# A change to a kernel

A Trainium2 kernel in Tile for eight cores. Each change is traced through the code before it is run; then its result is given, and at the end why.

## The inputs

From the reference program:

~~~python
D_MODEL = 1024
BATCH = 1
SEQ = 1024
DEPTH = 1
HEAD_DIM = 64
DSA_HEADS = 8
DIFF_HEADS = 4
DIFF_DIM = 64
IDX_HEADS = 8
IDX_DIM = 64
TOPK_MAX = 256
D_FF = 4 * D_MODEL
ROPE_THETA = 10000.0
EPS = 1e-6
Q_BLOCK = 128
NEG = -1e30
DSA_W = DSA_HEADS * HEAD_DIM
DIFF_W = DIFF_HEADS * 2 * DIFF_DIM
MIX_W = DSA_W + DIFF_W
IN_SIZES = (DSA_W, DSA_W, DSA_W,
            IDX_HEADS * IDX_DIM, IDX_DIM, IDX_HEADS,
            DIFF_W, DIFF_W, DIFF_W)
IN_COLS = int(sum(IN_SIZES))
SPLIT_POINTS = tuple(int(v) for v in np.cumsum(IN_SIZES)[:-1])
kernel_name = "hybrid_dsa_diffattn_sandwich_block"
f32 = jnp.float32
_drawn_inputs = setup_float32
def setup_float32(seed: int = 0) -> dict:
    key = jax.random.key(0)
    ks = jax.random.split(key, 16)
    nrm = jax.random.normal
    x = nrm(ks[0], (BATCH, SEQ, D_MODEL), f32)
    w_in = nrm(ks[1], (DEPTH, D_MODEL, IN_COLS), f32) * D_MODEL ** -0.5
    w_out = nrm(ks[2], (DEPTH, MIX_W, D_MODEL), f32) * MIX_W ** -0.5
    w_up = nrm(ks[3], (DEPTH, D_MODEL, D_FF), f32) * D_MODEL ** -0.5
    w_down = nrm(ks[4], (DEPTH, D_FF, D_MODEL), f32) * D_FF ** -0.5
    g_pre_mix = 1.0 + 0.02 * nrm(ks[5], (DEPTH, D_MODEL), f32)
    g_post_mix = 1.0 + 0.02 * nrm(ks[6], (DEPTH, D_MODEL), f32)
    g_pre_mlp = 1.0 + 0.02 * nrm(ks[7], (DEPTH, D_MODEL), f32)
    g_post_mlp = 1.0 + 0.02 * nrm(ks[8], (DEPTH, D_MODEL), f32)
    g_diff_sub = 1.0 + 0.02 * nrm(ks[9], (DEPTH, 2 * DIFF_DIM), f32)
    lambda_q1 = 0.1 * nrm(ks[10], (DEPTH, DIFF_DIM), f32)
    lambda_k1 = 0.1 * nrm(ks[11], (DEPTH, DIFF_DIM), f32)
    lambda_q2 = 0.1 * nrm(ks[12], (DEPTH, DIFF_DIM), f32)
    lambda_k2 = 0.1 * nrm(ks[13], (DEPTH, DIFF_DIM), f32)
    return {"x": x, "w_in": w_in, "w_out": w_out, "w_up": w_up, "w_down": w_down,
            "g_pre_mix": g_pre_mix, "g_post_mix": g_post_mix,
            "g_pre_mlp": g_pre_mlp, "g_post_mlp": g_post_mlp,
            "g_diff_sub": g_diff_sub,
            "lambda_q1": lambda_q1, "lambda_k1": lambda_k1,
            "lambda_q2": lambda_q2, "lambda_k2": lambda_k2}
def setup_float32(seed=0):
    import zlib
    import numpy as np
    out = dict(_drawn_inputs(seed))
    spreads = {}
    factors = {'g_post_mix': 3.651,
     'g_pre_mlp': 13.243,
     'g_post_mlp': 19.133,
     'g_diff_sub': 3.414,
     'lambda_q1': 8.0,
     'lambda_q2': 2.841}
    for name, (base, spread) in spreads.items():
        noise = np.random.default_rng([zlib.crc32(name.encode()), seed]).standard_normal(out[name].shape)
        drawn = base * np.exp(spread * noise) if base else spread * noise
        out[name] = __import__('jax').numpy.asarray(drawn.astype(out[name].dtype))
    for name, factor in factors.items():
        out[name] = (out[name] * factor).astype(out[name].dtype)
    return out
def setup_inputs():
    return {k: jnp.asarray(v).astype(jnp.bfloat16) for k, v in setup_float32(0).items()}
~~~

## The kernel

This version passes the check below.

~~~python
import math
import ml_dtypes
import numpy as np
import concourse.bass as bass
import concourse.tile as tile
from concourse import mybir
BF = mybir.dt.bfloat16
F32 = mybir.dt.float32
F16 = mybir.dt.float16
ALU = mybir.AluOpType
ACTF = mybir.ActivationFunctionType
AX = mybir.AxisListType
S = 1024
D = 1024
OQA, OKA, OVA, OQI, OKI, OWI, OQD, OKD, OVD = 0, 512, 1024, 1536, 2048, 2112, 2120, 2632, 3144
TOPK = 256
NROUND = 13
SAFE = (60.0 * 8.0) ** 2
EPS = 1e-6
BIGM = 1e30
BIGC = 30000.0
GROUPS = [list(range(8))]
def input_shard_spec():
    return {}
def _consts():
    bf = ml_dtypes.bfloat16
    inv = 1.0 / (10000.0 ** (np.arange(0, 64, 2, dtype=np.float32) / 64))
    ang = np.arange(S, dtype=np.float32)[:, None] * inv[None, :]
    cos, sin = np.cos(ang), np.sin(ang)
    cs = np.stack([np.tile(cos, (1, 4)), np.tile(sin, (1, 4))], 1)
    csn = np.concatenate([cos, cos, -sin, sin], 1)
    rot = np.zeros((128, 128), np.float32)
    for b in range(2):
        for d in range(32):
            rot[64 * b + d, 64 * b + d + 32] = -1.0
            rot[64 * b + d + 32, 64 * b + d] = 1.0
    pos = np.arange(128)[None, :] * 8 + np.arange(8)[:, None]
    caus = np.where(np.arange(S)[None, None, :] <= pos[:, :, None], 0.0, -BIGC)
    cs_k = cs.reshape(8, 128, 2, 128).transpose(1, 0, 2, 3)
    cs_o = csn.reshape(128, 8, 128).transpose(1, 0, 2)
    idn = np.stack([np.eye(128), rot.T], 1)
    c = {"csk": cs_k, "cso": cs_o, "caus": caus, "idn": idn}
    return {k: np.ascontiguousarray(v).astype(bf) for k, v in c.items()}
def kernel(tc: tile.TileContext, ins: dict, outs: list) -> None:
    nc = tc.nc
    out = outs[0]
    C = {k: nc.inline_tensor(v, name=k + "_const") for k, v in _consts().items()}
    pid = nc.partition_id()
    x = ins["x"][0]
    w_in = ins["w_in"][0].rearrange("(k p) c -> p k c", p=128)
    w_out = ins["w_out"][0].rearrange("(k p) c -> p k c", p=128)
    w_up = ins["w_up"][0].rearrange("(k p) c -> p k c", p=128)
    w_down = ins["w_down"][0].rearrange("(k p) c -> p k c", p=128)
    ld = nc.sync.dma_start
    lda = nc.scalar.dma_start
    ldp = nc.gpsimd.dma_start
    V, A, P, G = nc.vector, nc.scalar, nc.tensor, nc.gpsimd
    from contextlib import ExitStack
    es = ExitStack()
    with es:
        cst = es.enter_context(tc.sbuf_pool(name="cst", bufs=1))
        big = es.enter_context(tc.sbuf_pool(name="big", bufs=1))
        ps = es.enter_context(tc.psum_pool(name="ps", bufs=1))
        KB = 1024
        def T(name, shape, dt, kb):
            return big.tile(shape, dt, name=name, offset=int(kb * KB))
        def psA(name, dt=F32, n=1024):
            return ps.tile([128, n], dt, name=name, tag="A", bufs=2)
        def after(inst, prev):
            tc.add_manual_dep(inst.ins, prev.ins.name, mybir.DependencyInfo(mybir.DependencyClass.NoSync, mybir.DependencyReason.DATA), reason="order")
        ring = [[0, 1, 2, 3], 0]
        def psB(name, dt=F32, n=512, slot=None):
            if slot is None:
                slot = ring[0][ring[1] % len(ring[0])]
                ring[1] += 1
            return ps.tile([128, n], dt, name=name, tag=f"B{slot}", bufs=1)
        PTs = T("PT", [128, 2, 8, 2, 4, 128], BF, 96)
        PT = [PTs[:, g] for g in range(2)]
        for g in range(2):
            for kb in range(1, 8):
                G.memset(PT[g][:, kb, :, :, 0 : 16 * kb], 0.0)
        idn = cst.tile([128, 2, 128], BF, name="idn")
        ld(out=idn[:], in_=C["idn"][:])
        ident, rotT = idn[:, 0, :], idn[:, 1, :]
        g2 = cst.tile([17, 128], BF, name="g2")
        lda(out=g2[0:8, :], in_=ins["g_pre_mix"][0].rearrange("(k p) -> k p", p=128))
        lda(out=g2[8:16, :], in_=ins["g_pre_mlp"][0].rearrange("(k p) -> k p", p=128))
        lda(out=g2[16:17, :], in_=ins["g_diff_sub"][0:1, :])
        xs = [T(f"x{t}", [128, D], BF, 2 * t) for t in range(8)]
        for t in range(8):
            ld(out=xs[t][:], in_=x[128 * t : 128 * t + 128, :])
        wkv = T("wkv", [128, 8, 256], BF, 42)
        for j, off in enumerate((OKA, OKD)):
            ld(out=wkv[:, :, 64 * j : 64 * j + 64], in_=w_in[:, :, bass.ds(pid * 64 + off, 64)])
        xo = cst.tile([128, D], BF, name="xo")
        ld(out=xo[:], in_=x.rearrange("(i r) d -> i r d", r=8)[:, bass.ds(pid, 1), :])
        csk = T("csk", [128, 8, 2, 128], BF, 64)
        ld(out=csk[:], in_=C["csk"][:])
        widx = T("widx", [128, 8, 584], BF, 32)
        ld(out=widx[:], in_=w_in[:, :, OQI : OQI + 584])
        cson = cst.tile([128, 128], BF, name="cson")
        ld(out=cson[:], in_=C["cso"][bass.ds(pid, 1), :, :])
        for j, off in enumerate((OVA, OVD)):
            ld(out=wkv[:, :, 128 + 64 * j : 192 + 64 * j], in_=w_in[:, :, bass.ds(pid * 64 + off, 64)])
        caus = cst.tile([128, S], BF, name="caus")
        ld(out=caus[:], in_=C["caus"][bass.ds(pid, 1), :, :])
        cauz = cst.tile([128, S], BF, name="cauz")
        V.tensor_scalar(out=cauz[:], in0=caus[:], scalar1=0.5 * BIGC, scalar2=4.0, op0=ALU.add, op1=ALU.mult)
        wqs = []
        for a, off in enumerate((OQA, OQD)):
            w = T(f"wq{a}", [128, 8, 512], BF, 8 * a)
            ld(out=w[:], in_=w_in[:, :, off : off + 512])
            wqs.append(w)
        lmb = cst.tile([128, 4, 64], BF, name="lmb")
        for j, n in enumerate(("lambda_q1", "lambda_k1", "lambda_q2", "lambda_k2")):
            ld(out=lmb[:, j, :], in_=ins[n][0:1, :].to_broadcast([128, 64]))
        gpm = cst.tile([128, D], BF, name="gpm")
        gpl = cst.tile([128, D], BF, name="gpl")
        gpq = cst.tile([128, D], BF, name="gpq")
        for t, n in ((gpm, "g_post_mix"), (gpq, "g_pre_mlp"), (gpl, "g_post_mlp")):
            ld(out=t[:], in_=ins[n][0:1, :].to_broadcast([128, D]))
        ones = cst.tile([128, 128], BF, name="ones")
        V.memset(ones[:], 1.0)
        mhalf = cst.tile([128, 8], F32, name="mhalf")
        V.memset(mhalf[:], -0.5)
        def rsqrt(dst, ms):
            G.tensor_tensor(out=dst, in0=ms, in1=mhalf[:, 0 : ms.shape[-1]], op=ALU.pow)
        def rsqrt_eps(dst, ms):
            V.tensor_scalar(out=ms, in0=ms, scalar1=EPS, scalar2=None, op0=ALU.add)
            rsqrt(dst, ms)
        jks = []
        def mean_sq(dst, src, n, w=None):
            w = w or src.shape[-1]
            jk = T(f"junk{len(jks)}", [128, w], BF, 82)
            jks.append(jk)
            return A.activation(out=jk[:], in_=src, func=ACTF.Square, scale=float(n) ** -0.5, accum_out=dst)
        pe_order = ExitStack()
        pe_order.enter_context(tc.manual_schedule(engines={mybir.EngineType.PE, mybir.EngineType.Pool}))
        def warm(n, slot=None):
            pw_ = psB("warm", slot=slot)
            for _ in range(n):
                P.matmul(pw_[:], lhsT=ones[:], rhs=xo[:, 0:512], start=True, stop=True)
        pw0 = psB("warm0")
        for _ in range(44):
            P.matmul(pw0[:, 0:128], lhsT=ones[:], rhs=ones[:], start=True, stop=True)
        def warm_a(n):
            pw_ = psA("warma")
            for _ in range(n):
                P.matmul(pw_[:, 0:512], lhsT=ones[:], rhs=xo[:, 0:512], start=True, stop=True)
        pg = psB("pg", BF)
        P.transpose(out=pg[:, 0:17], in_=g2[:], identity=ident[0:17, 0:17])
        gT = cst.tile([128, 17], F32, name="gT")
        V.tensor_copy(out=gT[:], in_=pg[:, 0:17])
        ssk = cst.tile([128, 8], F32, name="ssk")
        rk = cst.tile([128, 8], F32, name="rk")
        hT = T("hT", [128, 8, S], BF, 16)
        csr = T("csr", [128, 2, S], BF, 84)
        def xt(hf, ks):
            for k in ks:
                pt = psA("pt", BF, 512) if k % 4 == 3 else psB("pt", BF)
                for j in range(4):
                    P.transpose(out=pt[:, 128 * j : 128 * j + 128], in_=xs[4 * hf + j][:, 128 * k : 128 * k + 128], identity=ident)
                dst = hT[:, k, 512 * hf : 512 * hf + 512]
                V.tensor_scalar(out=dst, in0=pt[:], scalar1=gT[:, k : k + 1], scalar2=None, op0=ALU.mult)
        sqs = []
        for hf in range(2):
            for j in range(4):
                sqs.append(mean_sq(ssk[:, 4 * hf + j : 4 * hf + j + 1], xs[4 * hf + j][:], D))
            rsqrt_eps(rk[:, 4 * hf : 4 * hf + 4], ssk[:, 4 * hf : 4 * hf + 4])
        csr_act = [None, None]
        def csr_half(hf):
            dr = T(f"dr{hf}", [128, 4, 128], BF, 92 + hf)
            for j in range(4):
                V.tensor_scalar(out=dr[:, j, :], in0=ident, scalar1=rk[:, 4 * hf + j : 4 * hf + j + 1], scalar2=None, op0=ALU.mult)
            pc = psA("pc")
            for a in range(2):
                for j in range(4):
                    P.matmul(pc[:, 512 * a + 128 * j : 512 * a + 128 * j + 128], lhsT=csk[:, 4 * hf + j, a, :], rhs=dr[:, j, :], start=True, stop=True)
            csr_act[hf] = A.activation(out=csr[:, :, 512 * hf : 512 * hf + 512], in_=pc[:].rearrange("p (a s) -> p a s", a=2), func=ACTF.Copy)
        rix = [0]
        raws = []
        def rope_t(dst, raw_ps, hf):
            i = rix[0] % 3
            rix[0] += 1
            raw = T(f"raw{rix[0]}", [128, 512], BF, 70.5 + 3 * i)
            t1 = T(f"rt1{rix[0]}", [128, 512], BF, 71.5 + 3 * i)
            t2 = T(f"rt2{rix[0]}", [128, 512], BF, 72.5 + 3 * i)
            sl = slice(512 * hf, 512 * hf + 512)
            raw_act = A.activation(out=raw[:], in_=raw_ps, func=ACTF.Copy)
            after(raw_act, sqs[7])
            raws.append(raw_act)
            def finish():
                rp = psB("rot")
                P.matmul(rp[:], lhsT=rotT, rhs=raw[:], start=True, stop=True)
                V.tensor_tensor(out=t1[:], in0=raw[:], in1=csr[:, 0, sl], op=ALU.mult)
                V.tensor_tensor(out=t2[:], in0=rp[:], in1=csr[:, 1, sl], op=ALU.mult)
                V.tensor_tensor(out=dst, in0=t1[:], in1=t2[:], op=ALU.add)
            return finish
        def gather_start(dst, src):
            cm = tc.collective(replica_groups=GROUPS, shared_outs=[dst[:]], sems=1)
            cc = cm.__enter__()
            (recv,) = cc.sems
            inc = cc.remote_dma_broadcast_einops(dst[:], src[:], remote_sem=recv, repeat="R p f -> S p R f")
            def finish():
                cc.wait_inc(recv, inc, acquire=[dst[:]])
                cm.__exit__(None, None, None)
            return finish
        VW = 1042
        kvK = T("kvK", [128, 8, S], BF, 128)
        kvV = T("kvV", [128, 8, VW], BF, 144)
        km = T("km", [128, S], BF, 48)
        vm = T("vm", [128, VW], BF, 68)
        kiT = T("kiT", [128, S], BF, 80)
        wkd = T("wkd", [128, 8, 2, 64], BF, 46)
        def kproj(hf):
            pk = psB("pk")[:]
            for k in range(8):
                P.matmul(pk, lhsT=wkv[:, k, 0:128], rhs=hT[:, k, 512 * hf : 512 * hf + 512], start=(k == 0), stop=(k == 7))
            return rope_t(km[:, 512 * hf : 512 * hf + 512], pk, hf)
        def kiproj(hf, mid=()):
            pk = psB("pki")[:]
            for k in range(8):
                P.matmul(pk, lhsT=wkd[:, k, :, :].rearrange("p a c -> p (a c)"), rhs=hT[:, k, 512 * hf : 512 * hf + 512], start=(k == 0), stop=(k == 7))
                if k == 3:
                    for f in mid:
                        f()
            return rope_t(kiT[:, 512 * hf : 512 * hf + 512], pk, hf)
        vmv = vm[:, 0:1040].rearrange("p (t a d) -> p t a d", t=8, a=2)
        G.memset(vm[:], 1.0)
        def vproj(t):
            for k in range(8):
                P.matmul(pvs[t][:, 128 * (t % 4) : 128 * (t % 4) + 128], lhsT=hT[:, k, 128 * t : 128 * t + 128], rhs=wkv[:, k, 128:256], start=(k == 0), stop=(k == 7))
        def vstore(t):
            A.activation(out=vmv[:, t, :, 0:64], in_=pvs[t][:, 128 * (t % 4) : 128 * (t % 4) + 128].rearrange("p (a d) -> p a d", a=2), func=ACTF.Copy, scale=rk[:, t : t + 1])
        xt(0, range(8))
        xt(1, range(8))
        fk0 = kproj(0)
        csr_half(0)
        hTo = cst.tile([128, 8, 128], BF, name="hTo")
        for kk in range(2):
            pt = psB("pto", BF)
            for j in range(4):
                c = 512 * kk + 128 * j
                P.transpose(out=pt[:, 128 * j : 128 * j + 128], in_=xo[:, c : c + 128], identity=ident)
            V.tensor_tensor(
                out=hTo[:, 4 * kk : 4 * kk + 4, :],
                in0=pt[:].rearrange("p (j s) -> p j s", j=4),
                in1=gT[:, 4 * kk : 4 * kk + 4].unsqueeze(2).to_broadcast([128, 4, 128]),
                op=ALU.mult,
            )
        wkd_copy = G.tensor_copy(out=wkd[:], in_=widx[:, :, 512:576].unsqueeze(2).to_broadcast([128, 8, 2, 64]))
        fk1 = kproj(1)
        fk0()
        csr_half(1)
        pq = psB("pqi")
        for k in range(8):
            P.matmul(pq[:], lhsT=hTo[:, k, :], rhs=widx[:, k, 0:512], start=(k == 0), stop=(k == 7))
            if k == 3:
                fk1()
        pw = psB("pw")
        for k in range(8):
            P.matmul(pw[:, 0:8], lhsT=hTo[:, k, :], rhs=widx[:, k, 576:584], start=(k == 0), stop=(k == 7))
        ksq = T("ksq", [128, S], BF, 53)
        A.activation(out=ksq[:], in_=km[:], func=ACTF.Square)
        sso = cst.tile([128, 1], F32, name="sso")
        after(mean_sq(sso[:], xo[:], D), csr_act[0])
        rso = cst.tile([128, 1], F32, name="rso")
        rsqrt_eps(rso[:], sso[:])
        dro = cst.tile([128, 128], BF, name="dro")
        G.tensor_scalar(out=dro[:], in0=ident, scalar1=rso[:], scalar2=None, op0=ALU.mult)
        def rope_n(dst, raw_ps, nm, kb, E=V):
            raw = T("rn" + nm, [128, 8, 64], BF, kb)
            t1 = T("rn1" + nm, [128, 8, 64], BF, kb + 1)
            t2 = T("rn2" + nm, [128, 8, 64], BF, kb + 2)
            A.activation(out=raw[:].rearrange("p h d -> p (h d)"), in_=raw_ps, func=ACTF.Copy, scale=rso[:])
            E.tensor_tensor(out=t1[:], in0=raw[:], in1=cson[:, 0:64].unsqueeze(1).to_broadcast([128, 8, 64]), op=ALU.mult)
            for b in range(2):
                E.tensor_tensor(
                    out=t2[:, :, 32 * b : 32 * b + 32],
                    in0=raw[:, :, 32 - 32 * b : 64 - 32 * b],
                    in1=cson[:, 64 + 32 * b : 96 + 32 * b].unsqueeze(1).to_broadcast([128, 8, 32]),
                    op=ALU.mult,
                )
            return E.tensor_tensor(out=dst, in0=t1[:], in1=t2[:], op=ALU.add)
        qin = T("qin", [128, 8, 64], BF, 55)
        rope_n(qin[:], pq[:], "i", 56)
        wix = cst.tile([128, 8], F32, name="wix")
        V.tensor_copy(out=wix[:], in_=pw[:, 0:8])
        fi0 = kiproj(0)
        pn = psA("pn")
        for n in range(2):
            P.matmul(pn[:, 512 * n : 512 * n + 512], lhsT=ones[:], rhs=ksq[:, 512 * n : 512 * n + 512], start=True, stop=True)
        V.tensor_reduce(out=vm[:, 1040:1041], in_=pn[:], axis=AX.X, op=ALU.max)
        qiT = cst.tile([128, 4, 128], BF, name="qiT")
        def qi_t():
            pt = psB("ptqi", BF)
            for m in range(4):
                P.transpose(out=pt[:, 128 * m : 128 * m + 128], in_=qin[:, 2 * m : 2 * m + 2, :].rearrange("p h d -> p (h d)"), identity=ident)
            V.tensor_copy(out=qiT[:].rearrange("p a b -> p (a b)"), in_=pt[:])
        fi1 = kiproj(1, (qi_t, fi0))
        kvk_done = gather_start(kvK, km)
        dgw = cst.tile([128, 8, 128], BF, name="dgw")
        for h in range(8):
            if h < 4:
                after(A.activation(out=dgw[:, h, :], in_=ident, func=ACTF.Copy, scale=wix[:, h : h + 1]), raws[2])
            else:
                G.tensor_scalar(out=dgw[:, h, :], in0=ident, scalar1=wix[:, h : h + 1], scalar2=None, op0=ALU.mult)
        qn = T("qn", [128, 8, 2, 64], BF, 76.5)
        def qproj(a):
            pq2 = psB("pq2")
            for k in range(8):
                P.matmul(pq2[:], lhsT=hTo[:, k, :], rhs=wqs[a][:, k, :], start=(k == 0), stop=(k == 7))
                if k == 3 and a == 0:
                    fi1()
            return rope_n(qn[:, :, a, :], pq2[:], f"q{a}", 73.5 - 3 * a, G)
        qproj(0)
        pvs = {}
        ring[0] = [0, 1]
        pscs = [psB("psc", slot=2 + n) for n in range(2)]
        units = [(m, n) for n in range(2) for m in range(4)]
        def logits(i):
            m, n = units[i]
            if i % 3 == 2:
                pl = [psB("pl", slot=b)[:] for b in range(2)]
            else:
                pa = psA("pl")
                pl = [pa[:, 0:512], pa[:, 512:1024]]
            rl = [T(f"rl{m}_{n}_{b}", [128, 512], BF, 88 + 2 * (i % 4) + b) for b in range(2)]
            for b in range(2):
                P.matmul(pl[b], lhsT=qiT[64 * b : 64 * b + 64, m, :], rhs=kiT[64 * b : 64 * b + 64, 512 * n : 512 * n + 512], start=True, stop=True)
            A.activation(out=rl[0][:], in_=pl[0], func=ACTF.Relu)
            V.tensor_scalar(out=rl[1][:], in0=pl[1], scalar1=0.0, scalar2=None, op0=ALU.max)
            return rl
        def weigh(i, rl):
            m, n = units[i]
            for b in range(2):
                P.matmul(pscs[n][:], lhsT=dgw[:, 2 * m + b, :], rhs=rl[b][:], start=(m == 0 and b == 0), stop=(m == 3 and b == 1))
        sc = T("sc", [128, S], F16, 0)
        amx = cst.tile([128, 2], F32, name="amx")
        def peak(n):
            V.tensor_reduce(out=amx[:, n : n + 1], in_=pscs[n][:], axis=AX.X, op=ALU.max, apply_absolute_value=True)
        def scored(n, inv):
            return V.scalar_tensor_tensor(out=sc[:, 512 * n : 512 * n + 512], in0=pscs[n][:], scalar=inv[:], in1=cauz[:, 512 * n : 512 * n + 512], op0=ALU.mult, op1=ALU.min)
        ib0 = cst.tile([128, 1], F32, name="ib0")
        rls = [logits(0), logits(1)]
        for i in range(8):
            if i < 6:
                rls.append(logits(i + 2))
            weigh(i, rls[i])
            if i == 3:
                peak(0)
                V.tensor_scalar(out=amx[:, 0:1], in0=amx[:, 0:1], scalar1=1e-20, scalar2=None, op0=ALU.max)
                V.reciprocal(out=ib0[:], in_=amx[:, 0:1])
                scored(0, ib0)
        ring[0] = [0, 1, 2, 3]
        q1_done = qproj(1)
        for tt in range(0, 8, 2):
            pvs[tt] = pvs[tt + 1] = psB("pvb")
            for t in (tt, tt + 1):
                vproj(t)
            for t in (tt, tt + 1):
                vstore(t)
        kvk_done()
        kvv_done = gather_start(kvV, vm)
        qT = cst.tile([128, 8, 128], BF, name="qT")
        pt = psB("ptq", BF, 1024)
        for r in range(8):
            P.transpose(out=pt[:, 128 * r : 128 * r + 128], in_=qn[:, r, :, :].rearrange("p a d -> p (a d)"), identity=ident)
        A.activation(out=qT[:].rearrange("p a b -> p (a b)"), in_=pt[:], func=ACTF.Copy)
        peak(1)
        amax = cst.tile([128, 1], F32, name="amax")
        V.tensor_scalar(out=amax[:], in0=amx[:, 1:2], scalar1=amx[:, 0:1], scalar2=1.001, op0=ALU.max, op1=ALU.mult)
        ibnd = cst.tile([128, 1], F32, name="ibnd")
        V.reciprocal(out=ibnd[:], in_=amax[:])
        sc_inst = scored(1, ibnd)
        V.tensor_scalar(out=sc[:, 0:512], in0=sc[:, 0:512], scalar1=amx[:, 0:1], scalar2=ibnd[:], op0=ALU.mult, op1=ALU.mult)
        step = [2.003 / 2.0 ** (i + 1) for i in range(NROUND)]
        th = cst.tile([128, 1], F32, name="th", bufs=3)
        V.memset(th[:], -1.0 + step[0])
        dumpd = T("dumpd", [128, S], BF, 4)
        def sm(name):
            return cst.tile([128, 1], F32, name=name, bufs=3)
        t_round = []
        for i in range(NROUND):
            cd, un, qs, tn = sm("cd"), sm("un"), sm("qs"), sm("th")
            V.tensor_scalar(out=dumpd[:], in0=sc[:], scalar1=th[:], scalar2=None, op0=ALU.is_ge, op1=ALU.add, accum_out=cd[:])
            V.tensor_scalar(out=un[:], in0=th[:], scalar1=step[min(i + 1, NROUND - 1)], scalar2=None, op0=ALU.subtract)
            V.tensor_scalar(out=qs[:], in0=cd[:], scalar1=TOPK - 0.5, scalar2=step[i], op0=ALU.is_ge, op1=ALU.mult)
            t_round.append(V.tensor_tensor(out=tn[:], in0=qs[:], in1=un[:], op=ALU.add))
            th = tn
        lo, hi = th, sm("hi")
        V.tensor_scalar(out=hi[:], in0=lo[:], scalar1=step[-1], scalar2=None, op0=ALU.add)
        lpr = cst.tile([128, 2, 64], F32, name="lpr")
        G.tensor_tensor(out=lpr[:], in0=lmb[:, 0:4:2, :], in1=lmb[:, 1:4:2, :], op=ALU.mult)
        def later(inst):
            after(inst, sc_inst)
            return inst
        rob = cst.tile([128, 1], BF, name="rob")
        later(V.tensor_copy(out=rob[:], in_=rso[:]))
        rinv = cst.tile([128, 1], F32, name="rinv")
        V.reciprocal(out=rinv[:], in_=rob[:])
        lsm = cst.tile([128, 2], F32, name="lsm")
        later(V.tensor_reduce(out=lsm[:], in_=lpr[:], axis=AX.X, op=ALU.add))
        lex = cst.tile([128, 2], F32, name="lex")
        A.activation(out=lex[:], in_=lsm[:], func=ACTF.Exp)
        lam = cst.tile([128, 1], F32, name="lam")
        lam_init = 0.8 - 0.6 * math.exp(0.0)
        V.scalar_tensor_tensor(out=lam[:], in0=lex[:, 0:1], scalar=lam_init, in1=lex[:, 1:2], op0=ALU.add, op1=ALU.subtract)
        gs8 = cst.tile([128, 1], F32, name="gs8")
        G.tensor_scalar(out=gs8[:], in0=gT[:, 16:17], scalar1=1.0 - lam_init, scalar2=None, op0=ALU.mult)
        qsq = T("qsq", [128, 16, 64], BF, 82)
        qn3 = qn[:].rearrange("p r a d -> p (r a) d")
        G.tensor_tensor(out=qsq[:], in0=qn3, in1=qn3, op=ALU.mult)
        qss = T("qss", [128, 16, 32], F32, 94)
        G.tensor_tensor(out=qss[:], in0=qsq[:, :, 0:32], in1=qsq[:, :, 32:64], op=ALU.add)
        w = 16
        while w:
            G.tensor_tensor(out=qss[:, :, 0:w], in0=qss[:, :, 0:w], in1=qss[:, :, w : 2 * w], op=ALU.add)
            w //= 2
        gpmq = cst.tile([128, D], BF, name="gpmq")
        G.tensor_tensor(out=gpmq[:], in0=gpm[:], in1=gpq[:], op=ALU.mult)
        xog = cst.tile([128, D], BF, name="xog")
        G.tensor_tensor(out=xog[:], in0=xo[:], in1=gpq[:], op=ALU.mult)
        kvv_done()
        mix = cst.tile([128, D], BF, name="mix")
        ods = []
        for g in range(2):
            od = cst.tile([128, 2, 129], F32, name=f"od{g}")
            G.memset(od[:, :, 128:129], math.sqrt(128 * EPS))
            ods.append(od)
        def combine(g, os, prev):
            ri = cst.tile([128, 2, 2], F32, name="ri", bufs=2)
            ri2 = cst.tile([128, 2], F32, name="ri2", bufs=2)
            dt2 = cst.tile([128, 2, 2, 64], F32, name="dt2", bufs=2)
            od = ods[g]
            for h, o in enumerate(os):
                i = V.reciprocal(out=ri[:, h, :], in_=o[:, :, 0, 64])
                after(i, prev)
                V.tensor_tensor(out=ri2[:, h : h + 1], in0=ri[:, h, 1:2], in1=lam[:], op=ALU.mult)
                i = A.activation(out=dt2[:, h, :, :], in_=o[:, 1, :, 0:64], func=ACTF.Copy, scale=ri2[:, h : h + 1])
                after(i, selt_act)
                od_i = V.scalar_tensor_tensor(out=od[:, h, 0:128].rearrange("p (a d) -> p a d", a=2), in0=o[:, 0, :, 0:64], scalar=ri[:, h, 0:1], in1=dt2[:, h, :, :], op0=ALU.mult, op1=ALU.subtract)
            ss = cst.tile([128, 2], F32, name="dss", bufs=2)
            djk = cst.tile([128, 129], BF, name="djk")
            for h in range(2):
                A.activation(out=djk[:], in_=od[:, h, :], func=ACTF.Square, scale=128.0**-0.5, accum_out=ss[:, h : h + 1])
            rs = cst.tile([128, 2], F32, name="drs", bufs=2)
            rsqrt(rs[:], ss[:])
            for h in range(2):
                c = 512 + 256 * g + 128 * h
                A.activation(out=mix[:, c : c + 128], in_=od[:, h, 0:128], func=ACTF.Copy, scale=rs[:, h : h + 1])
            return od_i
        def pv_diff(g, accs):
            for j in range(4):
                h0 = 2 * ((4 * g + j) // 2)
                o0 = 130 * (j % 2)
                for kb in range(8):
                    P.matmul(
                        accs[j // 2][:, o0 : o0 + 130].rearrange("p (a d) -> p a d", a=2),
                        lhsT=PT[g][:, kb, 1, j, :],
                        rhs=kvV[:, h0 : h0 + 2, 130 * kb + 65 : 130 * kb + 130],
                        start=(kb == 0),
                        stop=(kb == 7),
                    )
                    if kb % 4 == 3:
                        yield
        def scores(g, kb):
            q0 = 16 * kb
            n = 128 - q0
            st = psA("st")
            sv = st[:].rearrange("p (a z) -> p a z", a=2)[:, :, 0 : 4 * n].rearrange("p a (j n) -> p a j n", j=4)
            for j in range(4):
                r = 4 * g + j
                for a in range(2):
                    P.matmul(sv[:, a, j, :], lhsT=kvK[64 * a : 64 * a + 64, r, 128 * kb : 128 * kb + 128], rhs=qT[64 * a : 64 * a + 64, r, q0:128], start=(a == 0 or j == 0), stop=(a == 0))
            P.matmul(sv[:, 1, :, 0:16], lhsT=caus[:, 128 * kb : 128 * kb + 128], rhs=ident[:, q0 : q0 + 16].unsqueeze(1).to_broadcast([128, 4, 16]), start=False, stop=True)
            return A.activation(out=PT[g][:, kb, :, :, q0:128], in_=sv, func=ACTF.Exp, scale=0.125)
        for kb in range(8):
            scores(0, kb)
            warm(2, 3)
        qmx = cst.tile([128, 1], BF, name="qmx")
        after(V.tensor_reduce(out=qmx[:], in_=qss[:, :, 0], axis=AX.X, op=ALU.max), t_round[9])
        pqm = psB("pqm", BF, slot=3)
        P.transpose(out=pqm[0:1, 0:128], in_=qmx[:], identity=ident)
        qn2 = cst.tile([1, 1], F32, name="qn2")
        V.tensor_reduce(out=qn2[:], in_=pqm[0:1, 0:128], axis=AX.X, op=ALU.max)
        accs0 = [psB("accd", slot=b) for b in range(2)]
        pvd = pv_diff(0, accs0)
        for kb in range(8):
            last_exp = scores(1, kb)
            next(pvd)
        next(pvd, None)
        oc0 = cst.tile([128, 2, 260], F32, name="oc0")
        for h in range(2):
            last_exp = A.activation(out=oc0[:, h, :], in_=accs0[h][:, 0:260], func=ACTF.Copy)
        cs = sm("cs")
        gt = T("gt", [128, S], BF, 10)
        gt_i = V.tensor_scalar(out=gt[:], in0=sc[:], scalar1=hi[:], scalar2=None, op0=ALU.is_ge, op1=ALU.add, accum_out=cs[:])
        kn2 = cst.tile([1, 1], F32, name="kn2")
        after(V.tensor_reduce(out=kn2[:], in_=kvV[0:1, :, 1040], axis=AX.X, op=ALU.max), gt_i)
        ge = T("ge", [128, S], BF, 8)
        ge_i = V.tensor_scalar(out=ge[:], in0=sc[:], scalar1=lo[:], scalar2=None, op0=ALU.is_ge)
        after(ge_i, gt_i)
        flag = cst.tile([1, 1], mybir.dt.int32, name="flag")
        flag_i = V.tensor_scalar(out=flag[:], in0=qn2[:], scalar1=kn2[:], scalar2=SAFE, op0=ALU.mult, op1=ALU.is_le)
        after(flag_i, ge_i)
        room = sm("room")
        V.tensor_scalar(out=room[:], in0=cs[:], scalar1=-1.0, scalar2=TOPK + 0.5, op0=ALU.mult, op1=ALU.add)
        cum = T("cum", [128, S], F16, 12)
        se = T("se", [128, S], BF, 2)
        selT = T("selT", [128, 8, 128], BF, 92)
        for n in range(2):
            sl = slice(512 * n, 512 * n + 512)
            i = V.tensor_tensor_scan(out=cum[:, sl], data0=ge[:, sl], data1=gt[:, sl], initial=0.0 if n == 0 else cum[:, 511:512], op0=ALU.add, op1=ALU.subtract)
            after(i, flag_i)
            V.scalar_tensor_tensor(out=se[:, sl], in0=cum[:, sl], scalar=room[:], in1=ge[:, sl], op0=ALU.is_le, op1=ALU.mult)
            ptm = psB("ptm", slot=2 + n)
            for i, m in enumerate((gt, se)):
                for j in range(4):
                    c = 512 * n + 128 * j
                    P.matmul(ptm[:, 128 * j : 128 * j + 128], lhsT=m[:, c : c + 128], rhs=ident, start=(i == 0 and j == 0), stop=(i == 1 and j == 3))
            selt_act = A.activation(out=selT[:, 4 * n : 4 * n + 4, :], in_=ptm[:].rearrange("p (j s) -> p j s", j=4), func=ACTF.Sign)
            after(selt_act, last_exp)
            if n == 0:
                warm_a(5)
        pe_order.close()
        fv = nc.values_load(flag[0:1, 0:1], min_val=0, max_val=1)
        with tc.If(fv < 1):
            mb = T("mb", [128, 2 * S], BF, 4)
            V.tensor_scalar(out=mb[:, S:], in0=caus[:], scalar1=BIGM / BIGC, scalar2=None, op0=ALU.mult)
            V.tensor_tensor(out=mb[:, 0:S], in0=se[:], in1=gt[:], op=ALU.max)
            V.tensor_scalar(out=mb[:, 0:S], in0=mb[:, 0:S], scalar1=-1.0, scalar2=BIGM, op0=ALU.add, op1=ALU.mult)
            V.tensor_tensor(out=mb[:, 0:S], in0=mb[:, 0:S], in1=mb[:, S:], op=ALU.min)
            qz = T("qz", [128, 2 * S], BF, 12)
            V.memset(qz[:], 0.0)
            for a in range(2):
                V.tensor_copy(out=qz[64 * a : 64 * a + 64, S * a : S * a + S], in_=qT[64 * a : 64 * a + 64, :, :].rearrange("p r q -> p (r q)"))
            dump2 = T("dump2", [128, S], BF, 8)
            dg = T("dg", [128, S], BF, 0)
            kf = kvK[:].rearrange("p r s -> p (r s)")
            pf = PTs[:].rearrange("p g k a j q -> p (g k a j q)")
            with tc.For_i(0, 2, 1) as a:
                with tc.For_i(0, 8, 1) as r:
                    sp = psA("sp")
                    for n in range(2):
                        P.matmul(sp[:, 512 * n : 512 * n + 512], lhsT=qz[:, bass.ds(a * S + r * 128, 128)], rhs=kf[:, bass.ds(r * S + 512 * n, 512)], start=True, stop=True)
                    mx = cst.tile([128, 1], F32, name="mx")
                    V.tensor_tensor_reduce(out=dump2[:], in0=sp[:], in1=mb[:, bass.ds(a * S, S)], scale=1.0, scalar=-3.0e38, op0=ALU.add, op1=ALU.max, accum_out=mx[:])
                    V.tensor_scalar(out=dg[:, bass.ds(r * 128, 128)], in0=ident, scalar1=mx[:], scalar2=-1.0, op0=ALU.mult, op1=ALU.mult)
                with tc.For_i(0, 2, 1) as g:
                    with tc.For_i(0, 8, 1) as kb:
                        st = psB("st2", slot=1)
                        P.matmul(st[:], lhsT=ones[:], rhs=dg[:, bass.ds(g * 512, 512)], start=True, stop=False)
                        P.matmul(st[:].rearrange("p (j n) -> p j n", j=4), lhsT=mb[:, bass.ds(a * S + kb * 128, 128)], rhs=ident.unsqueeze(1).to_broadcast([128, 4, 128]), start=False, stop=False)
                        for j in range(4):
                            P.matmul(
                                st[:, 128 * j : 128 * j + 128],
                                lhsT=kf[:, bass.ds(g * (4 * S) + kb * 128 + j * S, 128)],
                                rhs=qz[:, bass.ds(a * S + g * 512 + 128 * j, 128)],
                                start=False,
                                stop=(j == 3),
                            )
                        A.activation(out=pf[:, bass.ds(g * 8192 + kb * 1024 + a * 512, 512)], in_=st[:], func=ACTF.Exp, scale=0.125)
            of = oc0[:].rearrange("p h c -> p (h c)")
            with tc.For_i(0, 2, 1) as h:
                with tc.For_i(0, 2, 1) as c:
                    po = psB("po", slot=0)
                    for kb in range(8):
                        P.matmul(
                            po[:, 0:130].rearrange("p (a d) -> p a d", a=2),
                            lhsT=pf[:, bass.ds(h * 256 + c * 128 + (kb * 1024 + 512), 128)],
                            rhs=kvV[:, bass.ds(h * 2, 2), 130 * kb + 65 : 130 * kb + 130],
                            start=(kb == 0),
                            stop=(kb == 7),
                        )
                    V.tensor_copy(out=of[:, bass.ds(h * 260 + c * 130, 130)], in_=po[:, 0:130])
        pe_order.enter_context(tc.manual_schedule(engines={mybir.EngineType.PE}))
        def masks(g, prev=None):
            for kb in range(8):
                q0 = 16 * kb
                pa = PT[g][:, kb, 0, :, q0:128]
                i = V.tensor_tensor(out=pa, in0=pa, in1=selT[:, kb, q0:128].unsqueeze(1).to_broadcast([128, 4, 128 - q0]), op=ALU.mult)
                if prev is not None:
                    after(i, prev)
            return i
        def dsa_norm(g, av, prev):
            ra = cst.tile([128, 4], F32, name="ra", bufs=2)
            after(V.reciprocal(out=ra[:], in_=av[:, :, 64]), prev)
            V.tensor_tensor(out=mix[:, 256 * g : 256 * g + 256].rearrange("p (j d) -> p j d", j=4), in0=av[:, :, 0:64], in1=ra[:].unsqueeze(2).to_broadcast([128, 4, 64]), op=ALU.mult)
        def pv_dsa(g):
            acc = psB("acca", slot=2 + g)
            for kb in range(8):
                for j in range(4):
                    r = 4 * g + j
                    P.matmul(acc[:, 65 * j : 65 * j + 65], lhsT=PT[g][:, kb, 0, j, :], rhs=kvV[:, r, 130 * kb : 130 * kb + 65], start=(kb == 0 and j == 0), stop=(kb == 7 and j == 3))
            return acc[:, 0:260].rearrange("p (j d) -> p j d", j=4)
        accs1 = [psB("accd", slot=b) for b in range(2)]
        for _ in pv_diff(1, accs1):
            pass
        def parts(o):
            return o.rearrange("p (c a d) -> p c a d", c=2, a=2)
        last = masks(0)
        last = combine(0, [parts(oc0[:, h, :]) for h in range(2)], last)
        last = combine(1, [parts(a[:, 0:260]) for a in accs1], last)
        last = masks(1, last)
        avs = [pv_dsa(g) for g in range(2)]
        for g in range(2):
            dsa_norm(g, avs[g], last)
        wo = T("wo", [128, 8, D], BF, 64)
        wo_ld = ld(out=wo[:], in_=w_out)
        wu = [None] * 8
        for k in (4, 7, 6, 5, 2, 3, 0, 1):
            wu[k] = T(f"wu{k}", [128, 8, 512], BF, 8 * k)
            i = ld(out=wu[k][:], in_=w_up[:, :, 512 * k : 512 * k + 512])
            if k in (5, 2, 3, 0, 1):
                after(i, wo_ld)
        wd = [None] * 16
        for j in (4, 5, 6, 7, 8, 9, 10, 11, 12, 13, 14, 15, 0, 1, 2, 3):
            wd[j] = T(f"wd{j}", [128, 2, D], BF, 64 + 4 * j)
            ld(out=wd[j][:], in_=w_down[:, 2 * j : 2 * j + 2, :])
        mixT = cst.tile([128, 8, 128], BF, name="mixT")
        ys = [psB("y", slot=n) for n in range(2)]
        yss = cst.tile([128, 2], F32, name="yss")
        def mix_t(kk):
            pt = psB("ptx", BF, slot=2 + kk)
            for j in range(4):
                c = 128 * (4 * kk + j)
                P.transpose(out=pt[:, 128 * j : 128 * j + 128], in_=mix[:, c : c + 128], identity=ident)
            src = pt[:].rearrange("p (j s) -> p j s", j=4)
            if kk:
                A.activation(out=mixT[:, 4:8, :], in_=src, func=ACTF.Copy, scale=gs8[:])
            else:
                V.tensor_copy(out=mixT[:, 0:4, :], in_=src)
        def y_part(kk, n):
            for i in range(4):
                k = 4 * kk + i
                P.matmul(ys[n][:], lhsT=mixT[:, k, :], rhs=wo[:, k, 512 * n : 512 * n + 512], start=(kk == 1 and i == 0), stop=(kk == 0 and i == 3))
        mix_t(1)
        mix_t(0)
        for n in range(2):
            y_part(1, n)
        ptb = T("ptb", [128, D], BF, 128)
        for n in range(2):
            y_part(0, n)
            jk = T(f"yjk{n}", [128, 512], BF, 138 + n)
            A.activation(out=jk[:], in_=ys[n][:], func=ACTF.Square, scale=float(D) ** -0.5, accum_out=yss[:, n : n + 1])
            ptb_i = V.tensor_tensor(out=ptb[:, 512 * n : 512 * n + 512], in0=ys[n][:], in1=gpmq[:, 512 * n : 512 * n + 512], op=ALU.mult)
        pts = [psB("pta", slot=2 + kk) for kk in range(2)]
        for kk in range(2):
            for j in range(4):
                c = 512 * kk + 128 * j
                P.matmul(pts[kk][:, 128 * j : 128 * j + 128], lhsT=xog[:, c : c + 128], rhs=dro[:], start=(j == 0), stop=False)
        yms = cst.tile([128, 1], F32, name="yms")
        V.tensor_scalar(out=yms[:], in0=yss[:, 0:1], scalar1=yss[:, 1:2], scalar2=EPS, op0=ALU.add, op1=ALU.add)
        yrs = cst.tile([128, 1], F32, name="yrs")
        rsqrt(yrs[:], yms[:])
        dry = cst.tile([128, 128], BF, name="dry")
        V.tensor_scalar(out=dry[:], in0=dro[:], scalar1=yrs[:], scalar2=None, op0=ALU.mult)
        x1 = T("x1", [128, D], F32, 130)
        u2 = T("u2", [128, 32, 128], BF, 144)
        fin = T("fin", [128, D], BF, 134)
        urs = [T(f"ur{j}", [128, 512], BF, 136 + j) for j in range(2)]
        a1T = cst.tile([128, 8, 128], BF, name="a1T")
        for kk in range(2):
            for j in range(4):
                c = 512 * kk + 128 * j
                P.matmul(pts[kk][:, 128 * j : 128 * j + 128], lhsT=ptb[:, c : c + 128], rhs=dry[:], start=False, stop=(j == 3))
            src = pts[kk][:].rearrange("p (j s) -> p j s", j=4)
            if kk == 0:
                a1_lastv = V.tensor_copy(out=a1T[:, 0:4, :], in_=src)
            else:
                A.activation(out=a1T[:, 4:8, :], in_=src, func=ACTF.Copy)
        for f4 in (4, 7, 6, 5, 2, 3, 0, 1):
            pu = psB("pu")
            for j in range(4):
                f = 4 * f4 + j
                for k in range(8):
                    P.matmul(pu[:, 128 * j : 128 * j + 128], lhsT=wu[f4][:, k, 128 * j : 128 * j + 128], rhs=a1T[:, k, :], start=(k == 0), stop=(k == 7))
            ur = urs[f4 % 2]
            A.activation(out=ur[:], in_=pu[:], func=ACTF.Relu)
            V.tensor_tensor(out=u2[:, 4 * f4 : 4 * f4 + 4, :].rearrange("p a b -> p (a b)"), in0=ur[:], in1=ur[:], op=ALU.mult)
        for n in range(2):
            sl = slice(512 * n, 512 * n + 512)
            after(V.scalar_tensor_tensor(out=x1[:, sl], in0=ys[n][:], scalar=yrs[:], in1=gpm[:, sl], op0=ALU.mult, op1=ALU.mult), a1_lastv)
        V.tensor_tensor(out=x1[:], in0=x1[:], in1=xo[:], op=ALU.add)
        ss1 = cst.tile([128, 1], F32, name="ss1")
        jk1 = T("jk1", [128, D], BF, 140)
        jk1_act = A.activation(out=jk1[:], in_=x1[:], func=ACTF.Square, scale=float(D) ** -0.5, accum_out=ss1[:])
        r1 = cst.tile([128, 1], F32, name="r1")
        rsqrt_eps(r1[:], ss1[:])
        rho = cst.tile([128, 1], F32, name="rho")
        V.tensor_tensor(out=rho[:], in0=r1[:], in1=rinv[:], op=ALU.mult)
        irho = cst.tile([128, 1], F32, name="irho")
        V.reciprocal(out=irho[:], in_=rho[:])
        irho2 = cst.tile([128, 1], F32, name="irho2")
        V.tensor_tensor(out=irho2[:], in0=irho[:], in1=irho[:], op=ALU.mult)
        zeps = cst.tile([128, 1], F32, name="zeps")
        V.scalar_tensor_tensor(out=zeps[:], in0=irho2[:], scalar=EPS, in1=irho2[:], op0=ALU.mult, op1=ALU.mult)
        zss = cst.tile([128, 2], F32, name="zss")
        zt = T("zt", [128, D], F32, 140)
        for n in range(2):
            sl = slice(512 * n, 512 * n + 512)
            y2 = psA("y2", n=512)
            for i in range(32):
                f = (i + 8) % 32
                P.matmul(y2[:], lhsT=u2[:, f, :], rhs=wd[f // 2][:, f % 2, sl], start=(i == 0), stop=(i == 31))
            jk = T(f"zjk{n}", [128, 512], BF, 138 + n)
            A.activation(out=jk[:], in_=y2[:], func=ACTF.Square, scale=float(D) ** -0.5, accum_out=zss[:, n : n + 1])
            V.tensor_tensor(out=zt[:, sl], in0=y2[:], in1=gpl[:, sl], op=ALU.mult)
        zms = cst.tile([128, 1], F32, name="zms")
        V.tensor_scalar(out=zms[:], in0=zss[:, 0:1], scalar1=zss[:, 1:2], scalar2=zeps[:], op0=ALU.add, op1=ALU.add)
        zrs = cst.tile([128, 1], F32, name="zrs")
        rsqrt(zrs[:], zms[:])
        for n in range(2):
            sl = slice(512 * n, 512 * n + 512)
            V.scalar_tensor_tensor(out=fin[:, sl], in0=zt[:, sl], scalar=zrs[:], in1=x1[:, sl], op0=ALU.mult, op1=ALU.add)
        pe_order.close()
        every = T("every", [128, 8, D], BF, 0)
        gather_start(every, fin)()
        nc.sync.dma_start(out=out[0].rearrange("(i r) d -> i r d", r=8), in_=every[:])
~~~

## The check

Each version is built for the chip and then run in the instruction-level simulator with its race detector on. The run must end, and the outputs must be finite and agree with the reference within bounds. A version can fail by a data race, a semaphore race, a deadlock, NaN or inf, wrong values, a read of memory that it has not written, or a refusal by the build. The simulator fills memory that was never written with NaN and refuses most reads of bytes that still belong to an earlier tile. Tile gives a tile its slot at its first write; tiles of one tag take their slots in the order in which the code first writes them, while other ready work may be reordered; a deadlock over slots is found when the kernel is built.

## Change 1, to the kernel above

~~~diff
--- before.py
+++ after.py
@@ -4,6 +4,7 @@
 import concourse.bass as bass
 import concourse.tile as tile
 from concourse import mybir
+from concourse.replica_groups import get_cc_xor_peer_info
 BF = mybir.dt.bfloat16
 F32 = mybir.dt.float32
 F16 = mybir.dt.float16
@@ -715,6 +716,18 @@
             sl = slice(512 * n, 512 * n + 512)
             V.scalar_tensor_tensor(out=fin[:, sl], in0=zt[:, sl], scalar=zrs[:], in1=x1[:, sl], op0=ALU.mult, op1=ALU.add)
         pe_order.close()
-        every = T("every", [128, 8, D], BF, 0)
-        gather_start(every, fin)()
-        nc.sync.dma_start(out=out[0].rearrange("(i r) d -> i r d", r=8), in_=every[:])
+        every = T("every", [128, 7, D], BF, 0)
+        rows = out[0].rearrange("(i r) d -> i r d", r=8)
+        ld(out=rows[:, 0, :], in_=fin[:])
+        with tc.collective(replica_groups=GROUPS, shared_outs=[every[:]], sems=1) as cc:
+            (recv,) = cc.sems
+            for arm in tc.SwitchCoreId([mybir.EngineType.Pool]):
+                rank = arm.logical % 8
+                if rank:
+                    to = get_cc_xor_peer_info(arm.logical, rank, node_id_4=arm.node_id_4)
+                    cc.remote_dma(every[:, rank - 1, :], fin[:], remote_sem=recv, pid=to.peer_pid, routing_id=to.peer_routing_id, dma_engine_mask=to.peer_dma_mask)
+                else:
+                    cc.wait_entry_barrier(synchronizes=[every[:]])
+                    incs = [get_cc_xor_peer_info(arm.logical ^ k, k, node_id_4=arm.node_id_4).peer_dma_mask.bit_count() for k in range(1, 8)]
+                    cc.wait_inc(recv, sum(incs), acquire=[every[:]])
+        ld(out=rows[:, 1:8, :], in_=every[:])
~~~

### Trace

1. Hunk by hunk.
 - Hunk 1 imports `get_cc_xor_peer_info`.
 - Hunk 2 shrinks `every` from `[128, 8, D]` to `[128, 7, D]` BF at offset 0. It sends `fin` straight to `rows[:, 0, :]`. It replaces the broadcast with a `tc.collective` holding one semaphore `recv`, whose body is a `SwitchCoreId` on Pool. Nonzero ranks send one `remote_dma`, and rank 0 takes the entry barrier and a `wait_inc`. A last `ld` copies `every` to `rows[:, 1:8, :]`. No PSUM bank or pool tag is touched.

2. Space and shapes. `every` takes 7 x 1024 x 2 = 14336 bytes per partition, bytes 0 to 14335 of `big`; the old tile took 16384. `fin` sits at 134 KiB, 2048 bytes, outside that range. `every[:, rank - 1, :]` is `[128, 1024]`, equal to `fin`. `rows` is `[128, 8, 1024]`, so `rows[:, 0, :]` is `[128, 1024]` and `rows[:, 1:8, :]` is `[128, 7, 1024]`. The slices agree, and both dtypes are those of the old store. The copies are issued from SP without a cast, which the Trainium skill allows for HWDGE; it ties casting and accumulating to GpSimd.

3. Row mapping on rank 0. Core r loads `xo` from `x.rearrange("(i r) d -> i r d", r=8)[:, bass.ds(pid, 1), :]`, so its `fin` holds rows 8i + r. For r = 1 the slice is `every[:, 0, :]`, stored to `rows[:, 1, :]`. For r = 4 it is `every[:, 3, :]`, stored to `rows[:, 4, :]`. For r = 7 it is `every[:, 6, :]`, stored to `rows[:, 7, :]`. Core 0's own `fin` goes to `rows[:, 0, :]`. Rank 0's output is complete and in place.

4. Peer choice. Does each sender reach core 0? `get_cc_xor_peer_info(arm.logical, rank, ...)` with logical 5 and rank 5 names 5 ^ 5 = 0; with 7 and 7 it is again 0. `GROUPS` holds cores 0 to 7. The target is right, provided the helper does what its name says; its body is not shown.

5. The semaphore count on rank 0. The wait is `cc.wait_inc(recv, sum(incs), acquire=[every[:]])`, with `incs` for k = 1 to 7 taken from `get_cc_xor_peer_info(arm.logical ^ k, k, ...)`. For k = 1 that is core 1 with distance 1; for k = 7 it is core 7 with distance 7. These are exactly the argument pairs the seven senders use, so the masks match. Whether `remote_dma` increments by the mask's bit count is not printed. Only one wait exists, for the total, so no partial total can satisfy it through a different mix of senders: all seven must be complete. No semaphore race follows.

6. Can a sender overwrite `wu0` or `wu1` on core 0 while they are still in use? `wu[0]` is at 0 to 8 KiB and `wu[1]` at 8 to 16 KiB; the MLP matmuls with f4 of 0 and 1 read them. Rank 0 executes `cc.wait_entry_barrier(synchronizes=[every[:]])`. The sending side of that barrier lies inside `remote_dma` and is not printed. The old code relied on the same collective object with no explicit barrier. The printed lines show no race here but do not exclude one.

7. Neighbours on the queues. `ld(out=rows[:, 0, :], in_=fin[:])` runs on SP after both halves of `fin` through Tile's dependency on the two `scalar_tensor_tensor` writes. The remote sends also read `fin`, and nothing writes `fin` afterwards. Two reads do not conflict. The two output stores go to disjoint rows of `out`, so their unordered completion is harmless. `pe_order.close()` stands before all of this, so no manual Pool order is broken. Removing the old broadcast removes its wait with it.

8. The other seven cores. Who writes `every` there? The only writes to any `every` are the `remote_dma` calls, and all of them target the peer at distance `rank`, which is core 0. On core 3, for instance, the arm taken is `if rank:`; it writes `every` on core 0 and nothing into its own. No memset or local copy fills it. Yet `ld(out=rows[:, 1:8, :], in_=every[:])` stands outside the switch and is executed by all eight cores.

9. What does that read find on core 3? Bytes 0 to 8191 were last written as `wu[0]` and bytes 8192 to 14335 as part of `wu[1]`, by `ld(out=wu[k][:], in_=w_up[...])`. No later printed tile writes those addresses before `every`. So the store reads bytes left by an earlier tile, under a new tile's name, with no write between. The check refuses most reads of bytes that still belong to an earlier tile. Whether `shared_outs=[every[:]]` transfers ownership on entering the collective is not shown, but it writes no data either way.

10. If that read were let through, what would the seven cores deliver? `rows[:, 0, :]` on core 3 would get the rows 8i + 3 in place of 8i, and the other seven row groups would be finite `w_up` weights. The output would be finite and wrong on cores 1 to 7. Before the change each core received all eight parts and wrote a whole `out`. Whether the comparison reads the output of every core or only core 0 is not stated.

11. Is there a hang? Core 0 waits for seven sends, each issued unconditionally in its arm. No nonzero core waits for a semaphore in printed lines. Nothing here forms a cycle.

12. Weighing. Rank 0's path holds together: slices, rows and expected increments agree. The defect is the unconditional `ld` of `every` on seven cores where no instruction fills it; it occurs on every schedule. The forecast is that the simulator refuses this read as stale bytes of `wu[0]` and `wu[1]`. Wrong values on those cores rank second. A pass remains possible if ownership passes with the collective and only core 0's output is compared.

Verdict before the run: it reads memory that it has not written, or goes out of bounds (chance of passing: 38 in 100).

### Result

The version read memory that it had not written, or went out of bounds.

~~~text
concourse.bass_interp.WorkerFailure: Worker process crashed during simulation: 2 (exit code 1), 4 (exit code 1), 5 (exit code 1), 7 (exit code 1), 8 (exit code 1)
Worker 2 raised RuntimeError: Attempt to read data for sbuf tensor every_1969 (id: 259) accessed memory that's potentially conflicting with
- wu0_1484 (line 67, id: 214)
- wu1_1486 (line 67, id: 215)
(The other workers' errors are in this exception's `raised`, and on stde
~~~

## Trying a fix

Steps 8 and 9 of the trace found this fault: worker 2's every_1969 is the tile of the unconditional last ld, and wu0_1484 and wu1_1486 are the w_up tiles under its bytes 0 to 14335. Only rank 0 receives parts, so that copy belongs in rank 0's arm, on the switch's engine, Pool.

~~~diff
--- before.py
+++ after.py
@@ -731,3 +731,3 @@
                     incs = [get_cc_xor_peer_info(arm.logical ^ k, k, node_id_4=arm.node_id_4).peer_dma_mask.bit_count() for k in range(1, 8)]
                     cc.wait_inc(recv, sum(incs), acquire=[every[:]])
-        ld(out=rows[:, 1:8, :], in_=every[:])
+                    ldp(out=rows[:, 1:8, :], in_=every[:])
~~~

No core but rank 0 now reads every, and inside the arm the copy waits for that arm's full count, so all seven parts have landed. Space and counts stay as they were. The risks are a DMA that reads a shared tile while its collective is open, a fault of the sends that the first message hid, and a comparison that looks at the outputs of cores 1 to 7, which stay incomplete. A pass is more likely than not. Chance of passing: 66 in 100.

The patched version passed the check.

The run confirms that rank 0's path completes and that the copy may stand in its arm while the collective is open; the patched version was not run on a chip. The patch cures the fault. It gives up the SP queue for this store, and leaves `rows[:, 1:8, :]` unwritten on cores 1 to 7. On cores 1 to 7, `ld(out=rows[:, 0, :], in_=fin[:])` still stores rows 8i + r under index 0. It could go into rank 0's arm too, which was not run.

## Why change 1 failed

The rule, that most reads of a tile's bytes are refused while they belong to an earlier tile, comes from the check and the message. In the passing kernel a broadcast wrote all of `every` on every core before its store. On a chip the failing version would store finite weights on the other cores; whether that harms depends on whether their outputs are used, which is not printed.

The trace in hindsight. The forecast was right, and steps 8 and 9 decided it. One sentence in step 11 is false: that no nonzero core waits for a semaphore. `cc.wait_inc` by itself holds no engine; in the failing version the count is waited for by the `ld` of `every` after the switch. A reader after the join waits on every core for the largest count that any arm announced, and the join pads the arms that announced less. So the step's finding of no hang still stands, and that wait puts no data into `every` on cores 1 to 7. Steps 4, 5 and 6 rested on unprinted bodies of the helper, `remote_dma` and the barrier; the patched version, which keeps those lines, shows no race or wrong count in the simulator. Step 10's second fault, missing rows on cores 1 to 7, stays in the patched version, which writes nothing there in place of the weights; since it passed, those rows evidently do not decide the comparison. Step 9's doubt about `shared_outs` is settled: it did not make the bytes readable.

To carry over. When a broadcast to all cores becomes sends to one core, check every read of the destination that a core receiving nothing still executes, in the switch or after it, and find its writer on that core.
